# A change to a kernel

A Trainium2 kernel in raw Bass. Each change is traced through the code before it is run; then its result is given, and at the end why.

## The inputs

From the reference program:

~~~python
D_MODEL = 1024
BATCH = 1
SEQ = 128
DEPTH = 1
DEC_BATCH = 1
DEC_SEQ = 512
PAST_LEN = 128
GRID_W = 64
D_RNN = 1024
RNN_HEADS = 16
RNN_HB = D_RNN // RNN_HEADS
CONV_W = 4
RG_C = 8.0
D_POOL = 512
POOL_WINDOWS = (2, 4, 8, 16)
POOL_GROUPS = 4
POOL_GW = D_POOL // POOL_GROUPS
D_IN = 2 * D_RNN + D_POOL + 2 * D_MODEL
PEER_HEADS = 8
PEER_DKEY = 256
PEER_DHALF = PEER_DKEY // 2
N_KEYS = 128
N_EXPERTS = N_KEYS * N_KEYS
PEER_TOPK = 16
PEER_BLOCK = 128
EPS = 1e-6
POS_BASE = 10000.0
kernel_name = 'hybrid_rglru_pool_peer_flow_step'
_drawn_inputs = setup_inputs
def setup_inputs(seed: int = 0) -> dict:
    key = jax.random.key(seed)
    ks = jax.random.split(key, 32)
    f32 = jnp.float32
    def nrm(k, shape, scale):
        return jax.random.normal(k, shape, f32) * scale
    a8 = jax.random.uniform(ks[14], (DEPTH, 2, D_RNN), f32, 0.9, 0.999)
    sig = a8 ** (1.0 / RG_C)
    rg_lambda = jnp.log(sig) - jnp.log1p(-sig)
    return {
        'x_prompt': nrm(ks[0], (BATCH, SEQ, D_MODEL), 1.0),
        'x_sample': nrm(ks[1], (DEC_BATCH, DEC_SEQ, D_MODEL), 1.0),
        'state_rglru': nrm(ks[2], (DEC_BATCH, DEPTH, 2, D_RNN), 0.5),
        'c': nrm(ks[3], (DEC_BATCH, D_MODEL), 1.0),
        'c_ctx': nrm(ks[4], (D_MODEL,), 1.0),
        'norm1_g': 1.0 + nrm(ks[5], (DEPTH, D_MODEL), 0.02),
        'norm2_g': 1.0 + nrm(ks[6], (DEPTH, D_MODEL), 0.02),
        'w_mod': nrm(ks[7], (DEPTH, D_MODEL, 6 * D_MODEL), D_MODEL ** -0.5),
        'b_mod': nrm(ks[8], (DEPTH, 6 * D_MODEL), 0.01),
        'w_in': nrm(ks[9], (DEPTH, D_MODEL, D_IN), D_MODEL ** -0.5),
        'conv_w': nrm(ks[10], (DEPTH, CONV_W, D_RNN), CONV_W ** -0.5),
        'conv_b': nrm(ks[11], (DEPTH, D_RNN), 0.01),
        'rg_wa': nrm(ks[12], (DEPTH, 2, RNN_HEADS, RNN_HB, RNN_HB), RNN_HB ** -0.5),
        'rg_ba': nrm(ks[13], (DEPTH, 2, D_RNN), 0.01),
        'rg_wx': nrm(ks[15], (DEPTH, 2, RNN_HEADS, RNN_HB, RNN_HB), RNN_HB ** -0.5),
        'rg_bx': nrm(ks[16], (DEPTH, 2, D_RNN), 0.01),
        'rg_lambda': rg_lambda,
        'w_up_rnn': nrm(ks[17], (DEPTH, D_RNN, D_MODEL), D_RNN ** -0.5),
        'pool_w': nrm(ks[18], (DEPTH, POOL_GROUPS, POOL_GW, POOL_GW), POOL_GW ** -0.5),
        'pool_b': nrm(ks[19], (DEPTH, D_POOL), 0.01),
        'pool_scale': 1.0 + nrm(ks[20], (DEPTH, D_POOL), 0.02),
        'w_up_pool': nrm(ks[21], (DEPTH, D_POOL, D_MODEL), D_POOL ** -0.5),
        'w_o': nrm(ks[22], (DEPTH, D_MODEL, D_MODEL), D_MODEL ** -0.5),
        'peer_wq': nrm(ks[23], (DEPTH, D_MODEL, PEER_HEADS * PEER_DKEY), D_MODEL ** -0.5),
        'peer_keys': nrm(ks[24], (DEPTH, PEER_HEADS, 2, N_KEYS, PEER_DHALF), PEER_DHALF ** -0.5),
        'peer_u': nrm(ks[25], (DEPTH, N_EXPERTS, D_MODEL), D_MODEL ** -0.5),
        'peer_v': nrm(ks[26], (DEPTH, N_EXPERTS, D_MODEL), 1.0),
        'final_g': 1.0 + nrm(ks[27], (D_MODEL,), 0.02),
    }
def setup_inputs(seed=0):
    import zlib
    import numpy as np
    out = dict(_drawn_inputs(seed))
    spreads = {}
    factors = {'rg_ba': 32.162,
     'rg_bx': 16.334,
     'pool_b': 4.361,
     'pool_scale': 3.482,
     'final_g': 29.426,
     'conv_b': 2.73}
    for name, (base, spread) in spreads.items():
        noise = np.random.default_rng([zlib.crc32(name.encode()), seed]).standard_normal(out[name].shape)
        drawn = base * np.exp(spread * noise) if base else spread * noise
        out[name] = __import__('jax').numpy.asarray(drawn.astype(out[name].dtype))
    for name, factor in factors.items():
        out[name] = (out[name] * factor).astype(out[name].dtype)
    return out
~~~

## The kernel

This version passes the check below. Parts that the changes do not touch are left out, as marked.

~~~python
import concourse.bass as bass
from concourse import mybir
D = 1024
KC = D // 128
TA, TB = 128, 512
T = TA + TB
HALF = T // 2
NT = T // 128
HEADS, TOPK, NKEY = 8, 16, 128
SLOTS = HEADS * TOPK
EPS = 1e-6
RAW, SPL, SBANKS = 4, 2, 2
# ... lines 13 to 16 left out
PW = PADX + TA + PADX + TB + PADX
BIG = -3.0e38
UR = 4
V_N1, V_N2, V_BMOD, V_CW, V_CB, V_BA, V_BX, V_LAM, V_PB, V_PS, V_FG, V_ST, V_END = (
    0, 8, 16, 64, 96, 104, 120, 136, 152, 156, 160, 168, 184)
NB = 124
# ... lines 23 to 53 stand in the diff
G = {p: n for n, p in enumerate(products())}
POS = {p: n for n, p in enumerate(stream())}
def dram_block(name, m):
    if name == "mod":
        return m if m < 16 else 36 + 8 * ((m - 16) // 4) + 2 * ((m - 16) % 4) + 1
    base, step = {"xp": (16, 1), "xr": (20, 1), "yr": (28, 1), "ga": (36, 8), "upr": (38, 8), "gb": (40, 8),
                  "upp": (42, 8), "wo": (100, 1), "wq": (108, 1)}[name]
    return base + step * m
P_U = len(G)
P_V = P_U + NE
# ... lines 64 to 70 stand in the diff
    eng.sem_inc(settled, 1)
class Chain:
    def __init__(self, eng, sem, settled):
        self.eng, self.sem, self.settled, self.total, self.base, self.n, self.looping = eng, sem, settled, 0, 0, 0, False
# ... lines 75 to 85 left out
    def wait(self):
        if isinstance(self.base, int):
            self.eng.wait_ge(self.sem, self.base + self.n)
        else:
            hold(self.eng, self.sem, self.base + self.n, self.settled)
# ... lines 91 to 93 left out
def build(nc, xT, posT, cT, vecs_d, iota_d, invc_d, gw_d, pw_d, keys_d, wblk, ublk, u_tab, v_tab, ident_d, iota128_d, gel_d, gate_d, yT, st_out):
# ... lines 95 to 97 left out
    keep = []
    def sb(name, shape, dt=f32):
        g = nc.sbuf_tensor(name, shape, dt)
        t = g.__enter__()
        keep.append(g)
        return t
    def free_to(mark):
        while len(keep) > mark:
            keep.pop().__exit__(None, None, None)
# ... lines 107 to 110 left out
    pbHi = sb("pbHi", [128, 4, T], f32r)
    pbLo = sb("pbLo", [128, 4, T], f32r)
    raw = sb("raw", [128, RAW, D])
    wHi = sb("wHi", [128, SPL, D], f32r)
# ... lines 115 to 122 left out
    mod = sb("mod", [128, 48, 2])
# ... lines 124 to 129 left out
    halves_mark = len(keep)
# ... lines 131 to 134 left out
    free_to(halves_mark)
    hHi = sb("hHi", [128, KC, T], f32r)
    hLo = sb("hLo", [128, KC, T], f32r)
    stage_mark = len(keep)
    hs = sb("hs", [128, KC, T])
    sq = sb("sq", [128, 2, T])
    rstd = sb("rstd", [128, T])
    keys_mark = len(keep)
# ... lines 143 to 149 stand in the diff
    invc = sb("invc", [128, 4, T])
    px = sb("px", [128, PW])
    ps1 = sb("ps1", [128, PW])
    ps2 = sb("ps2", [128, PW])
    pooled = sb("pooled", [128, T])
    pyf = sb("pyf", [128, T])
    pbias = sb("pbias", [128, 4])
    free_to(rec_mark)
    xrp = sb("xrp", [128, 2, W + 3])
    xc = sb("xc", [128, 2, W])
    gr = [sb(f"gr{d}", [128, 2, WH]) for d in range(2)]
    gi = [sb(f"gi{d}", [128, 2, WH]) for d in range(2)]
# ... lines 162 to 172 stand in the diff
    S01 = sb("S01", [128, 4, NT * NKEY])
    v16 = sb("v16", [128, 2, 2, TOPK])
    i16 = sb("i16", [128, 2, 2, NT * TOPK], u32)
    cand = sb("cand", [128, TOPK * TOPK])
# ... lines 177 to 183 left out
    free_to(stage_mark)
# ... lines 185 to 190 left out
    late_mark = len(keep)
    S27 = sb("S27", [128, 12, NT * NKEY])
    free_to(late_mark)
# ... lines 194 to 203 left out
    P = [nc.psum_tensor(f"P{b}", [128, 2, 512], f32).__enter__() for b in range(4)]
    names = ("x_ld c_ld pos_ld small_ld keys_ld x_sv x_re tb_ready x_ready ones_ready csig_ready c_ready sq_done sq_used ms_ready std_ready norm_t "
             "hF_ready hi_ready lo_ready prod_done xpp_ready pooled_ready poolmm_done py_ready sp_e sp_ready "
             "conv_done gates_done sig_done gates_act dir_done a_ready merged_ready score_done S_ready "
             "head_done scm_ready exp_ready tr_done htok_ready e_ready row_free act_ready gel_ready acc_ready "
             "accT_done x3_ready y_ready y_st st_st st_ready dve_c act_c mod_ready pool_held dve_held "
             "w_hi act_held eg_ready gel_free bank_free gmm_done oh_ready sm_ready tr2_done wf_ready "
             "whi_ready wlo_ready crow_mm crow_ready crow_tr mod_read").split()
    gel_st = [sem(f"gel_st{j}") for j in range(2)]
    gate_st = [sem(f"gate_st{j}") for j in range(2)]
    gs_ld = [sem(f"gs_ld{j}") for j in range(4)]
    s = {n: sem(n) for n in names}
    raw_ld = [sem(f"raw_ld{j}") for j in range(RAW)]
    raw_used = [sem(f"raw_used{j}") for j in range(RAW)]
    psum_free = [sem(f"psum_free{j}") for j in range(4)]
    row_ld = [sem(f"row_ld{j}") for j in range(UR)]
    block = nc.Block().__enter__()
    crow = tb[0:2, :, :].rearrange("p k t -> p (k t)")[:, 0:16 * 128]
# ... lines 222 to 226 left out
    def used(eng, name, m):
        pos = POS[name, m]
        eng.wait_ge(raw_used[pos % RAW], pos // RAW - 3)
    def evicted(eng, name, m):
        g = G[name, m]
        eng.wait_ge(psum_free[g % 2], g // 2 + 1)
    def multiplied(eng, name, m):
        eng.wait_ge(s["prod_done"], G[name, m] + 1)
    x_save = gel_d.rearrange("n p t -> (n p t)")[0:128 * KC * T].rearrange("(p k t) -> p k t", p=128, k=KC)
# ... lines 236 to 239 left out
    def _(sp_):
# ... lines 241 to 243 left out
        for n, (name, m) in enumerate(stream()):
            if n == RAW:
                sp_.dma_start(x[:, :, :], xT).then_inc(s["x_ld"], 16)
                sp_.dma_start(hs[:, :, 0:TB], posT).then_inc(s["pos_ld"], 16)
            if n == 18:
# ... lines 249 to 255 stand in the diff
            if (name, m) == ("wo", 6):
                sp_.wait_ge(s["merged_ready"], KC)
                sp_.dma_start(keysT[:, :, :], keys_d).then_inc(s["keys_ld"], 16)
            j = n % RAW
            if RAW <= n < 16 + RAW:
                sp_.wait_ge(s["crow_mm"], (n - RAW) // 2 + 1)
            elif n >= RAW:
                sp_.wait_ge(raw_used[j], n // RAW - 4)
            kk = 512 if name == "upp" else D
            sp_.dma_start(raw[:, j, 0:kk], wblk[dram_block(name, m), :, 0:kk]).then_inc(raw_ld[j], 16)
        with sp_.Fori(0, NE // RAW) as i:
            for j in range(RAW):
                sp_.wait_ge(raw_used[j], i + B_U // RAW - 4)
                sp_.dma_start(raw[:, j, :], ublk[ds(i * RAW + j, 1), :, :].rearrange("a p n -> (a p) n")
                              ).then_inc(raw_ld[j], 16)
        def value_block(i, j):
            sp_.wait_ge(raw_used[j], i + B_V // RAW - 4)
            sp_.dma_start(raw[:, j, :], v_tab[ds(i * (RAW * 128) + j * 128, 128), :]).then_inc(raw_ld[j], 16)
# ... lines 274 to 281 left out
        for j in range(RAW):
# ... lines 283 to 286 left out
        for j in range(RAW):
            gate_block(0, j)
        with sp_.Fori(1, NE // RAW) as i:
            for j in range(RAW):
# ... lines 291 to 293 left out
        sp_.dma_start(st_out, stfin[:, :, :]).then_inc(s["st_st"], 16)
        sp_.wait_ge(s["y_ready"], KC)
        sp_.dma_start(yT, hs[:, :, :]).then_inc(s["y_st"], 16)
        sp_.wait_ge(s["st_st"], 16)
# ... lines 298 to 303 stand in the diff
            pool.tensor_tensor(wLo[:, g % 2, 0:kk], raw[:, r, 0:kk], wHi[:, g % 2, 0:kk].bitcast(f32),
                               ALU.subtract).then_inc(raw_used[r], 1)
        def low(i, prod, j):
            pool.wait_ge(s["w_hi"], i * 4 + (prod + j + 1))
# ... lines 308 to 313 stand in the diff
                low(i, P_U, j)
        def indices(i, base, n, g):
            pool.tensor_copy(Eg[:, g, 0:n], E[:, ds(i * (2 * n) + (base % SLOTS + g * n), n)]).then_inc(s["eg_ready"], 1)
# ... lines 317 to 337 left out
    def _(pe):
        def cols(t2, k, h):
            return t2[:, k, h * HALF:(h + 1) * HALF]
        def product(name, m, hi, lo, kk=KC, settled=None):
            g = G[name, m]
            used(pe, name, m)
            if g >= 2:
                pe.wait_ge(psum_free[g % 2], g // 2)
            for k in range(kk):
                st = (k == 0)
                if settled is not None:
                    pe.wait_ge(s["lo_ready"], settled + k + 1)
                for a, (w_, xs) in enumerate(((wHi, (hi, lo)), (wLo, (hi,)))):
                    for b, x_ in enumerate(xs):
                        for h in range(2):
                            last = nc.tensor.matmul(P[g % 2][:, h, 0:HALF], w_[:, g % 2, k * 128:(k + 1) * 128],
                                                    cols(x_, k, h), start=(st and a == 0 and b == 0),
                                                    stop=(k == kk - 1 and a == 1))
            last.then_inc(s["prod_done"], 1)
# ... lines 357 to 365 left out
        def modulation(m):
            n = POS["mod", m]
            pe.wait_ge(raw_ld[n % RAW], n // RAW * 16 + 16)
            for k in range(KC):
                last = nc.tensor.matmul(P[3][:, MODB(m), MODC + m * 2:MODC + m * 2 + 2], raw[:, n % RAW, k * 128:(k + 1) * 128],
                                        cvec[:, 2 * k:2 * k + 2], start=(k == 0), stop=(k == KC - 1))
            last.then_inc(raw_used[n % RAW], 1)
        def pool_matmul(m):
            pe.wait_ge(s["pooled_ready"], m + 1)
            if m > 0:
                pe.wait_ge(s["py_ready"], m)
            for h in range(2):
                last = nc.tensor.matmul(P[2][:, h, 0:HALF], poolw[:, m, :], pooled[:, h * HALF:(h + 1) * HALF],
                                        start=True, stop=True)
            last.then_inc(s["poolmm_done"], 1)
        def modulation_rows(r):
            a = 2 * r % RAW
            for j in (a, a + 1):
                pe.wait_ge(raw_ld[j], r // 2 * 16 + 16)
            for k in range(KC):
                last = nc.tensor.matmul(P[r // 4][0:2, r // 2 % 2, r % 2 * 256:r % 2 * 256 + 256]
                                        .rearrange("p (a n) -> p a n", a=2), cvec[:, 2 * k:2 * k + 2],
                                        raw[:, a:a + 2, k * 128:(k + 1) * 128], start=(k == 0), stop=(k == KC - 1))
            last.then_inc(s["crow_mm"], 1)
# ... lines 390 to 396 left out
        for half in range(2):
            pe.wait_ge(s["crow_ready"], half + 1)
            for m in range(8 * half, 8 * half + 8):
                last = nc.tensor.transpose(P[3][:, 1, MODC + m * 2:MODC + m * 2 + 2], crow[:, m * 128:(m + 1) * 128],
# ... lines 401 to 412 stand in the diff
            if m or d:
                pe.wait_ge(s["sig_done"], 2 * m + d)
            for kind in range(2):
                for h in range(2):
# ... lines 417 to 424 stand in the diff
                if n == 1:
                    gates(m, 1)
                if name == "upp":
# ... lines 428 to 458 stand in the diff
            if (i, j) == (0, 1):
                pe.wait_ge(s["mod_read"], 2)
            pr = 2 + j % 2
            if i * 4 + j >= 2:
                pe.wait_ge(s["S_ready"], i * 4 + j - 1)
            for t in range(NT):
                last = nc.tensor.matmul(P[pr][:, t // 4, (t % 4) * 128:(t % 4 + 1) * 128],
                                        qf[j % 2][:, t * 128:(t + 1) * 128],
# ... lines 467 to 473 stand in the diff
                    product("wq", i * 4 + j + 1, hHi, hLo)
                scores(i, j)
        pe.wait_ge(s["S_ready"], 16)
        for k in range(KC):
            last = nc.tensor.transpose(P[2][:, k // 4, (k % 4) * 128:(k % 4 + 1) * 128], hs[:, k, 0:TA], ident[:, :])
        last.then_inc(s["tr_done"], 1)
        pe.wait_ge(psum_free[0], N_PAIR)
        def expert_scores(i, n0, j):
            pe.wait_ge(raw_used[j], i + ((B_U + n0) // 4 - 3))
            pe.wait_ge(s["gel_free"], i * 4 + (n0 + j + 1))
            for k in range(KC):
                for a, (w_, xs) in enumerate(((wHi, (hHi, hLo)), (wLo, (hHi,)))):
                    for b, x_ in enumerate(xs):
                        last = nc.tensor.matmul(P[0][:, j % 2, :], w_[:, j % 2, k * 128:(k + 1) * 128],
                                                x_[:, k, TA:T], start=(k == 0 and a == 0 and b == 0),
# ... lines 489 to 494 left out
        for t in range(4):
            for dst, src in ((P[1][:, 0, :], keysel[:, 0, :]), (P[1][:, 1, :], keysel[:, 1, :]), (P[3][:, 0, :], SC)):
# ... lines 497 to 509 left out
        def values(i, j, first=False, final=False):
            pe.wait_ge(raw_used[j], i + (B_V // 4 - 3))
            pe.wait_ge(s["wlo_ready"], i * 4 + (j + 1))
# ... lines 513 to 534 left out
    def _(act):
        def actf(out, in_, f, **kw):
            return nc.scalar.activation(out, in_, f, **kw)
        def squares(n):
            for k in range(KC):
# ... lines 540 to 545 left out
                actf(sq[:, k % 2, :], x[:, k, :], ACT.Square).then_inc(s["sq_done"], 1)
        def split(g):
            name, m = products()[g]
            n, kk = POS[name, m], 512 if name == "upp" else D
            act.wait_ge(raw_ld[n % RAW], n // RAW * 16 + 16)
            if g >= 2:
                act.wait_ge(s["prod_done"], g - 1)
            actf(wHi[:, g % 2, 0:kk], raw[:, n % RAW, 0:kk], ACT.Copy).then_inc(s["w_hi"], 1)
        def w_hi(p, j, use, sl):
            act.wait_ge(raw_ld[j], use * 16 + 16)
            act.wait_ge(s["prod_done"], p - 1)
            actf(wHi[:, sl, :], raw[:, j, :], ACT.Copy).then_inc(s["w_hi"], 1)
        def his(n0, n, dst, src, ready, r0):
            with act.Fori(0, n) as k:
                act.wait_ge(ready, k + (r0 + 1))
                actf(dst[:, ds(k, 1), :], src[:, ds(k, 1), :], ACT.Copy).then_inc(s["hi_ready"], 1)
        def normed(n, scl, sh0):
            act.wait_ge(s["ms_ready"], n + 1)
            actf(rstd[:, :], rstd[:, :], ACT.Sqrt).then_inc(s["std_ready"], 1)
            if scl is None:
                return
            act.wait_ge(s["mod_ready"], n + 1)
            with act.Fori(0, KC) as k:
                act.wait_ge(s["norm_t"], k + (n * KC + 1))
                hk = hs[:, ds(k, 1), :].rearrange("p a n -> p (a n)")
                for g, (c0, c1) in enumerate(((0, TA), (TA, T))):
                    last = actf(hk[:, c0:c1], hk[:, c0:c1], ACT.Identity,
                                scale=scl[:, ds(k, 1), g:g + 1].rearrange("p a n -> p (a n)"),
                                bias=mod[:, ds(k + sh0, 1), g:g + 1].rearrange("p a n -> p (a n)"))
                last.then_inc(s["hF_ready"], 1)
                act.wait_ge(s["hF_ready"], k + (n * KC + 1))
                actf(hHi[:, ds(k, 1), :], hs[:, ds(k, 1), :], ACT.Copy).then_inc(s["hi_ready"], 1)
        act.sem_inc(s["gel_free"], 2)
        act.sem_inc(s["bank_free"], 2)
        act.wait_ge(s["c_ld"], 48)
        actf(csig[:, :], cvec[:, :], ACT.Sigmoid).then_inc(s["csig_ready"], 1)
        act.wait_ge(s["sp_e"], 1)
        actf(spt[:, 0, :], spt[:, 0, :], ACT.Exp).then_inc(s["act_c"], 1)
        act.wait_ge(s["x_ready"], 1)
# ... lines 585 to 605 stand in the diff
            act.wait_ge(s["py_ready"], m + 1)
            actf(pbHi[:, m, :], pyf[:, :], ACT.Copy).then_inc(s["hi_ready"], 1)
        def xr_out(m):
            g = G["xr", m]
            split(g + 2)
            multiplied(act, "xr", m)
            if m >= 2:
                act.wait_ge(s["conv_done"], m - 1)
            for (c0, c1, o) in ((0, TA, 2), (TA, HALF, 2 + GAP), (HALF, T, 2 + GAP)):
                h = c0 // HALF
                last = actf(xrp[:, m % 2, c0 + o:c1 + o], P[g % 2][:, h, c0 - h * HALF:c1 - h * HALF], ACT.Copy)
            last.then_inc(psum_free[g % 2], 1)
        def yr_out(m):
            g = G["yr", m]
            split(g + 2)
            multiplied(act, "yr", m)
            if m >= 2:
                act.wait_ge(s["a_ready"], m - 1)
            actf(halves(gy[:, m % 2, :]), P[g % 2][:, :, 0:HALF], ACT.Gelu_apprx_tanh).then_inc(psum_free[g % 2], 1)
        def gb_out(m):
            g = G["gb", m]
            split(g + 2)
            multiplied(act, "gb", m)
            if m >= 2:
                act.wait_ge(s["tb_ready"], m - 1)
            actf(halves(sgb[:, m % 2, :]), P[g % 2][:, :, 0:HALF], ACT.Sigmoid).then_inc(psum_free[g % 2], 1)
        def upp_out(m):
            g = G["upp", m]
# ... lines 634 to 651 stand in the diff
            around = beside(m)
            out_of(*around[0])
            sigs(m, 1)
            act.wait_ge(s["act_c"], 1 + 4 * m + 2)
            for d in range(2):
                actf(gr[d][:, :, :], gr[d][:, :, :], ACT.Tanh, scale=sp4[:, d * 8 + m:d * 8 + m + 1]
                     ).then_inc(s["act_c"], 1)
            act.wait_ge(s["act_c"], 1 + 4 * m + 4)
            for d in range(2):
# ... lines 661 to 684 stand in the diff
            if j < 14:
                split(G["wq", j] + 2)
            else:
                w_hi(G["wq", j] + 2, j % 2, B_U // RAW, j % 2)
            multiplied(act, "wq", j)
            if j >= 2:
                act.wait_ge(s["score_done"], j - 1)
            actf(qf[j % 2][:, :].rearrange("p (h n) -> p h n", h=2), P[j % 2][:, :, 0:HALF], ACT.Copy
                 ).then_inc(psum_free[j % 2], 1)
        def s_out(j):
            act.wait_ge(s["score_done"], j + 1)
            pr = 2 + j % 2
            S_ = S01[:, j, :] if j < 4 else S27[:, j - 4, :]
            actf(S_[:, 0:512], P[pr][:, 0, :], ACT.Copy)
            actf(S_[:, 512:640], P[pr][:, 1, 0:128], ACT.Copy).then_inc(s["S_ready"], 1)
# ... lines 700 to 705 left out
        actf(htok[:, :].rearrange("p (h n) -> p h n", h=2), P[2][:, :, :], ACT.Copy).then_inc(s["htok_ready"], 1)
        def gelu_out(i, n0, j):
# ... lines 708 to 713 left out
            actf(gel[:, h, :], P[0][:, h, :], ACT.Gelu_apprx_tanh).then_inc(s["gel_free"], 1)
# ... lines 715 to 723 left out
        actf(SC[:, :], SCm[:, :], ACT.Exp).then_inc(s["exp_ready"], 1)
        def gates_out(t, half, kept=False):
            if kept:
                act.wait_ge(gate_st[half], t * 16)
            elif not isinstance(t, int):
                act.wait_ge(gate_st[half], t * 16)
                act.sem_inc(s["act_held"], 1)
# ... lines 731 to 752 left out
        actf(wgt[:, :], actv[:, :], ACT.Gelu_apprx_tanh).then_inc(s["gel_ready"], 1)
        def value_halves(i, j):
# ... lines 755 to 758 left out
            actf(wfHi[:, j % 2, :], wf[:, j % 2, :], ACT.Copy).then_inc(s["whi_ready"], 1)
# ... lines 760 to 768 left out
    def _(dve):
        V = nc.vector
        ch = Chain(dve, s["dve_c"], s["dve_held"])
        def los(n0, n, dst, hi, src):
            with dve.Fori(0, n) as k:
                dve.wait_ge(s["hi_ready"], k + (n0 + 1))
                V.tensor_tensor(dst[:, ds(k, 1), :], src[:, ds(k, 1), :], hi[:, ds(k, 1), :].bitcast(f32),
                                ALU.subtract).then_inc(s["lo_ready"], 1)
        def mods(m0, cnt):
            if m0:
                used(dve, "mod", m0 + cnt - 1)
            else:
                dve.wait_ge(s["crow_tr"], 1)
            for g in range(2):
                ch.link(V.tensor_tensor(mod[:, m0:m0 + cnt, g], P[3][:, MODB(m0), MODC + 2 * m0 + g:MODC + 2 * (m0 + cnt):2],
                                        vecs[:, V_BMOD + m0:V_BMOD + m0 + cnt], ALU.add))
            ch.wait()
# ... lines 786 to 790 left out
        def inv_rms(n):
            dve.wait_ge(s["sq_used"], (n + 1) * KC)
            V.tensor_scalar(rstd[:, :].rearrange("p (h n) -> p h n", h=2), P[2][:, :, 0:HALF], 1.0 / D, EPS,
                            ALU.mult, ALU.add).then_inc(s["ms_ready"], 1)
# ... lines 795 to 804 left out
        V.tensor_tensor(cvec[:, :], cvec[:, :], csig[:, :], ALU.mult).then_inc(s["c_ready"], 1)
        dve.wait_ge(s["x_ld"], 16)
        dve.wait_ge(s["pos_ld"], 16)
        V.tensor_tensor(x[:, :, TA:T], x[:, :, TA:T], hs[:, :, 0:TB], ALU.add).then_inc(s["x_ready"], 1)
# ... lines 809 to 815 left out
        ch.step(V.tensor_scalar(z_, e_, 2.0, None, ALU.add))
        ch.step(V.reciprocal(z_, z_))
        ch.step(V.tensor_tensor(z_, z_, e_, ALU.mult))
        ch.step(V.tensor_tensor(z2, z_, z_, ALU.mult))
        ch.step(V.tensor_scalar(e_, z2, 1.0 / 17.0, 1.0 / 15.0, ALU.mult, ALU.add))
        for n in (13, 11, 9, 7, 5, 3, 1):
            ch.step(V.tensor_tensor(e_, e_, z2, ALU.mult))
            ch.step(V.tensor_scalar(e_, e_, 1.0 / n, None, ALU.add))
        ch.step(V.tensor_tensor(e_, e_, z_, ALU.mult))
        ch.step(V.tensor_scalar(z_, lam, -1.0, 0.0, ALU.mult, ALU.max))
        ch.step(V.scalar_tensor_tensor(out=sp[:, :], in0=e_, scalar=2.0, in1=z_, op0=ALU.mult, op1=ALU.add))
        V.tensor_scalar(sp4[:, :], sp[:, :], 4.0, None, ALU.mult).then_inc(s["sp_ready"], 1)
        V.tensor_tensor(pbias[:, :], vecs[:, V_PB:V_PB + 4], vecs[:, V_PS:V_PS + 4], ALU.mult)
        V.memset(px[:, :], 0.0).then_inc(s["xpp_ready"], 1)
        inv_rms(0)
        for half in range(2):
            dve.wait_ge(s["crow_mm"], 4 * half + 4)
            V.tensor_copy(crow[:, half * 1024:(half + 1) * 1024].rearrange("p (b n) -> p b n", b=2), P[half][0:2, :, :]
                          ).then_inc(s["crow_ready"], 1)
        mods(0, 16)
        scale(scl1, 8, V_N1, s["mod_ready"])
# ... lines 837 to 842 stand in the diff
            step = 0
            for lev in range(m + 1):
                a, b = (1, 0) if lev == 0 else (1 << (lev - 1), 1 << (lev - 1))
                if lev == 0:
                    ch.step(V.tensor_tensor(ps1[:, 1:PW], px[:, 0:PW - 1], px[:, 1:PW], ALU.add))
                    lo_, hi_ = 1, PW
                    src, dst = ps1, ps2
                else:
                    ch.step(V.tensor_tensor(dst[:, lo_ + a:hi_ - b], src[:, lo_:hi_ - a - b],
                                            src[:, lo_ + a + b:hi_], ALU.add))
# ... lines 853 to 856 left out
            for (c0, c1, o) in ((0, TA, PADX), (TA, T, 2 * PADX)):
                ch.link(V.tensor_tensor(pooled[:, c0:c1], src[:, c0 + o:c1 + o], invc[:, m, c0:c1], ALU.mult))
            ch.wait()
# ... lines 860 to 869 stand in the diff
            if m >= 2:
                dve.wait_ge(s["gates_done"], 2 * (m - 1))
            o = xc[:, m % 2, :]
            ch.step(V.tensor_scalar(o, xrp[:, m % 2, 0:W], col(V_CW + m), col(V_CB + m), ALU.mult, ALU.add))
            for k in range(1, 4):
                ins = V.scalar_tensor_tensor(out=o, in0=xrp[:, m % 2, k:k + W], scalar=col(V_CW + 8 * k + m), in1=o,
                                             op0=ALU.mult, op1=ALU.add)
# ... lines 877 to 881 left out
        def direction(m, d):
# ... lines 883 to 885 left out
            ch.step(V.tensor_scalar(gq[:, :], r, 1.0, None, ALU.add))
            ch.step(V.reciprocal(gq[:, :], gq[:, :]))
            ch.link(V.tensor_scalar(r, gq[:, :], 2.0, -1.0, ALU.mult, ALU.add))
            ch.link(V.tensor_tensor(i_, i_, xc[:, m % 2, :], ALU.mult))
            ch.step(V.scalar_tensor_tensor(out=t_, in0=t_, scalar=2.0, in1=gq[:, :], op0=ALU.mult, op1=ALU.mult))
            ch.step(V.tensor_tensor(t_, t_, i_, ALU.mult))
            h = hdir[d]
            for g, (c0, c1) in enumerate(((0, TA), (TA + GAP, TA + GAP + TB))):
                init = 0.0 if g == 0 else vecs[:, V_ST + d * 8 + m:V_ST + d * 8 + m + 1]
                if d == 0:
                    o_, a_, b_ = h[:, c0:c1], r[:, c0:c1], t_[:, c0:c1]
                elif c0 == 0:
                    o_, a_, b_ = h[:, c1 - 1::-1], r[:, c1 - 1::-1], t_[:, c1 - 1::-1]
                else:
                    o_, a_, b_ = h[:, c1 - 1:c0 - 1:-1], r[:, c1 - 1:c0 - 1:-1], t_[:, c1 - 1:c0 - 1:-1]
                last = V.tensor_tensor_scan(out=o_, data0=a_, data1=b_, initial=init, op0=ALU.mult, op1=ALU.add)
# ... lines 902 to 907 left out
        def pooled_gate(m):
            evicted(dve, "gb", m)
            evicted(dve, "upp", m)
            V.tensor_tensor(tb[:, m, :], tb[:, m, :], sgb[:, m % 2, :], ALU.mult).then_inc(s["tb_ready"], 1)
        conv(0)
# ... lines 913 to 918 stand in the diff
                last = V.tensor_tensor(hs[:, m, c0:c1], hdir[0][:, c0 + o:c1 + o], hdir[1][:, c0 + o:c1 + o], ALU.add)
# ... lines 920 to 942 stand in the diff
            pr = G["wo", m] % 2
            multiplied(dve, "wo", m)
            for (c0, c1, g) in ((0, TA, 0), (TA, HALF, 1), (HALF, T, 1)):
                h = c0 // HALF
                last = V.scalar_tensor_tensor(out=x[:, m, c0:c1], in0=P[pr][:, h, c0 - h * HALF:c1 - h * HALF],
                                              scalar=mod[:, 16 + m, g:g + 1], in1=x[:, m, c0:c1],
# ... lines 949 to 955 stand in the diff
        mods(40, 8)
        dve.sem_inc(s["mod_read"], 1)
        HC = NT * TOPK
        keysel4 = keysel[:, :, :].rearrange("p a (t s) -> p a t s", t=NT)
# ... lines 960 to 965 left out
        def search(now, before):
            if now is not None:
# ... lines 968 to 971 left out
            if before is not None:
# ... lines 973 to 976 left out
            if now is not None:
# ... lines 978 to 1017 left out
        before = None
# ... lines 1019 to 1032 left out
        V.scalar_tensor_tensor(out=E[:, :], in0=keysel[:, 0, 0:SLOTS], scalar=float(NKEY), in1=keysel[:, 1, 0:SLOTS],
                               op0=ALU.mult, op1=ALU.add).then_inc(s["e_ready"], 1)
# ... lines 1035 to 1039 left out
        dve.sem_inc(s["row_free"], UR)
# ... lines 1041 to 1049 left out
        def low(i, j):
            dve.wait_ge(s["w_hi"], i * 4 + (P_U + NE // 2 + j + 1))
# ... lines 1052 to 1083 left out
        def weigh(i, g):
# ... lines 1085 to 1087 left out
            V.scalar_tensor_tensor(out=a_, in0=rows[:, g % UR, :], scalar=wgt[:, ds(i * 4 + g, 1)], in1=a_,
                                   op0=ALU.mult, op1=ALU.add).then_inc(s["row_free"], 1)
        def expert_weights(i):
            for j in range(4):
# ... lines 1092 to 1099 left out
                dve.wait_ge(s["whi_ready"], i * 4 + (j + 1))
                V.tensor_tensor(wfLo[:, j % 2, :], wf[:, j % 2, :], wfHi[:, j % 2, :].bitcast(f32), ALU.subtract
                                ).then_inc(s["wlo_ready"], 1)
# ... lines 1103 to 1109 left out
        V.tensor_tensor(acc[:, :], acc[:, :], accB[:, :], ALU.add).then_inc(s["acc_ready"], 1)
# ... lines 1111 to 1121 left out
        with dve.Fori(0, KC) as k:
            V.scalar_tensor_tensor(out=hs[:, ds(k, 1), :].rearrange("p a n -> p (a n)"),
                                   in0=x[:, ds(k, 1), :].rearrange("p a n -> p (a n)"),
                                   scalar=vecs[:, ds(k + V_FG, 1)], in1=rstd[:, :],
                                   op0=ALU.mult, op1=ALU.mult).then_inc(s["y_ready"], 1)
# ... lines 1127 to 1180 left out
def kernel(**inputs):
# ... lines 1182 to 1187 left out
    args = [nc.dram_tensor("in_" + n, a.shape, f32, kind="ExternalInput").ap() for n, a in arrays.items()]
    args.append(nc.dram_tensor("gel_scratch", (NE, 128, TB), f32, kind="Internal").ap())
    args.append(nc.dram_tensor("gate_scratch", (NE, 128, TB), f32, kind="Internal").ap())
    args.append(nc.dram_tensor("yT", (128, KC, T), f32, kind="ExternalOutput").ap())
    args.append(nc.dram_tensor("st", (128, 2, KC), f32, kind="ExternalOutput").ap())
# ... lines 1193 to 1197 left out
~~~

## The check

Each version is built for the chip and then run in the instruction-level simulator with its race detector on. The run must end, and the outputs must be finite and agree with the reference within bounds. A version can fail by a data race, a semaphore race, a deadlock, NaN or inf, wrong values, a read of memory that it has not written, or a refusal by the build. The simulator fills memory that was never written with NaN and refuses most reads of bytes that still belong to an earlier tile. The race detector takes semaphore waits and drains, with what follows from them, as order. Queue order serves between TensorE's matmuls and transposes, except in the row-tile case below; on another engine it does not order a compute instruction's write after an earlier compute instruction's read, whatever the distance. It also counts as data races, when nothing orders them, two engines on one PSUM bank and 32-partition quadrant, reads included; two matmuls from different row tiles of one tiling mode into one bank and quadrant; and two Pool instructions in which different Q7 cores both read or both write the same 16 partitions, the cores being counted from each operand's start partition. A wait on an engine's compute instruction covers its earlier compute instructions. Most reads of SBUF or PSUM bytes last written under another tensor's name are refused, padding included.

## Change 1, to the kernel above

~~~diff
--- before.py
+++ after.py
@@ -23,31 +23,34 @@
 NE = 128
 B_U, B_V = NB, NB + NE
 def products():
-    out = [("xp", m) for m in range(4)] + [("xr", 0), ("yr", 0), ("xr", 1)]
+    out = [("xp", 0), ("yr", 0), ("xp", 1), ("yr", 1), ("xp", 2), ("gb", 0), ("xp", 3), ("gb", 1), ("xr", 0), ("xr", 1)]
     for m in range(KC):
         out += beside(m)
-    out += [("gb", KC - 1), ("upp", KC - 1), ("ga", 0), ("ga", 1)]
+    out += [("ga", m) for m in range(2, 6)]
     for m in range(KC):
         out.append(("upr", m))
-        if m + 2 < KC:
-            out.append(("ga", m + 2))
+        if m + 6 < KC:
+            out.append(("ga", m + 6))
     return out + [("wo", m) for m in range(KC)] + [("wq", m) for m in range(16)]
 def beside(m):
-    out = [("xr", m + 2)] if m + 2 < KC else []
-    out += [("yr", m + 1)] if m + 1 < KC else []
-    return out + ([("gb", m - 1), ("upp", m - 1)] if m else [])
+    if m == 0:
+        return [("xr", 2), ("ga", 0), ("ga", 1), ("upp", 0)]
+    if m < 6:
+        return [("xr", m + 2), ("yr", m + 1), ("gb", m + 1), ("upp", m)]
+    return [("yr", 7), ("gb", 7)] if m == 6 else [("upp", 6), ("upp", 7)]
 def after(name, m):
     if name == "ga":
-        return 16 + m
+        return [14 + m] if m >= 2 else []
     if name == "upr":
-        return 24 + m
-    return 32 + m if name == "wo" else None
+        return [22 + m]
+    if name == "wo":
+        return [30 + 2 * m, 31 + 2 * m] if m < 2 else [32 + m]
+    return []
 def stream():
     out = [("mod", m) for m in range(16)]
     for name, m in products():
         out.append((name, m))
-        if after(name, m) is not None:
-            out.append(("mod", after(name, m)))
+        out += [("mod", n) for n in after(name, m)]
         if (name, m) == ("wq", 1):
             out += [("mod", 40 + n) for n in range(8)]
     return out
@@ -64,7 +67,7 @@
 N_PAIR = P_U // 2
 MODC = 416
 def MODB(m):
-    return 0 if 32 <= m < 40 else 1
+    return 0 if 30 <= m < 40 else 1
 S_H1, S_PB, S_A, S_MG, S_H2, S_END = 0, 8, 12, 20, 28, 36
 def hold(eng, sem, value, settled):
     eng.wait_ge(sem, value)
@@ -143,7 +146,7 @@
     tb = sb("tb", [128, KC, T])
     gy = sb("gy", [128, 2, T])
     sgb = sb("sgb", [128, 2, T])
-    mix_mark = len(keep)
+    gw_mark = len(keep)
     gw = sb("gw", [128, 32, 128])
     poolw = sb("poolw", [128, 4, 128])
     rec_mark = len(keep)
@@ -162,11 +165,11 @@
     gs = [sb(f"gs{d}", [128, 2, WH]) for d in range(2)]
     gq = sb("gq", [128, W])
     hdir = [sb(f"hdir{d}", [128, W]) for d in range(2)]
-    free_to(mix_mark)
+    free_to(gw_mark)
+    sgaA = sb("sgaA", [128, 4, T])
     aHi = sb("aHi", [128, KC, T], f32r)
     aLo = sb("aLo", [128, KC, T], f32r)
-    sga = gy
-    tm1 = [sq[:, 0, :], sq[:, 1, :]]
+    sga = [sq[:, m % 2, :] if m < 2 or m >= 6 else sgaA[:, m - 2, :] for m in range(KC)]
     free_to(keys_mark)
     keysT = sb("keysT", [128, 16, NKEY])
     qf = [sq[:, 0, :], sq[:, 1, :]]
@@ -249,7 +252,7 @@
                 for dst, src in ((invc[:, :, :], invc_d), (poolw[:, :, :], pw_d), (gw[:, :, :], gw_d),
                                  (iota16[:, :], iota_d), (iota128[:, :], iota128_d)):
                     sp_.dma_start(dst, src).then_inc(s["small_ld"], 16)
-            if (name, m) == ("ga", 4):
+            if (name, m) == ("upr", 0):
                 multiplied(sp_, "upp", KC - 1)
                 sp_.wait_ge(s["x_sv"], 16)
                 sp_.dma_start(x[:, :, :], x_save).then_inc(s["x_re"], 16)
@@ -298,6 +301,10 @@
         sp_.wait_ge(s["y_st"], 16)
     @block.gpsimd
     def _(pool):
+        def high_of(name, m):
+            g, n = G[name, m], POS[name, m]
+            pool.wait_ge(raw_ld[n % RAW], n // RAW * 16 + 16)
+            pool.tensor_copy(wHi[:, g % 2, :], raw[:, n % RAW, :]).then_inc(s["w_hi"], 1)
         def low_of(name, m):
             g, r, kk = G[name, m], POS[name, m] % RAW, 512 if name == "upp" else D
             pool.wait_ge(s["w_hi"], g + 1)
@@ -308,6 +315,8 @@
             pool.tensor_tensor(wLo[:, j % 2, :], raw[:, j, :], wHi[:, j % 2, :].bitcast(f32),
                                ALU.subtract).then_inc(raw_used[j], 1)
         for name, m in products():
+            if G[name, m] < 2:
+                high_of(name, m)
             low_of(name, m)
         with pool.Fori(0, NE // 2 // 4) as i:
             for j in range(4):
@@ -401,12 +410,20 @@
                                            ident[0:2, 0:2])
         last.then_inc(s["crow_tr"], 1)
         product("xp", 0, hHi, hLo, settled=S_H1)
+        product("yr", 0, hHi, hLo)
         pe.wait_ge(s["small_ld"], 16 * NSMALL)
-        for m in range(1, 4):
-            product("xp", m, hHi, hLo)
-            pool_matmul(m - 1)
+        product("xp", 1, hHi, hLo)
+        pool_matmul(0)
+        product("yr", 1, hHi, hLo)
+        product("xp", 2, hHi, hLo)
+        pool_matmul(1)
+        product("gb", 0, hHi, hLo)
+        product("xp", 3, hHi, hLo)
+        pool_matmul(2)
+        product("gb", 1, hHi, hLo)
         product("xr", 0, hHi, hLo)
         pool_matmul(3)
+        product("xr", 1, hHi, hLo)
         def gates(m, d):
             if d == 0:
                 pe.wait_ge(s["conv_done"], m + 1)
@@ -417,8 +434,6 @@
                     last = nc.tensor.matmul(P[2 + kind][:, h, 0:WH], gw[:, (d * 2 + kind) * 8 + m, :],
                                             xc[:, m % 2, h * WH:(h + 1) * WH], start=True, stop=True)
             last.then_inc(s["gates_done"], 1)
-        product("yr", 0, hHi, hLo)
-        product("xr", 1, hHi, hLo)
         for m in range(KC):
             gates(m, 0)
             for n, (name, b) in enumerate(beside(m)):
@@ -428,31 +443,30 @@
                     product(name, b, pbHi, pbLo, 4)
                 else:
                     product(name, b, hHi, hLo)
-        product("gb", KC - 1, hHi, hLo)
-        product("upp", KC - 1, pbHi, pbLo, 4)
-        product("ga", 0, hHi, hLo)
-        pe.wait_ge(s["sig_done"], 2 * KC)
-        modulation(after("ga", 0))
-        product("ga", 1, hHi, hLo)
-        modulation(after("ga", 1))
+        def modulations(name, m):
+            for n in after(name, m):
+                modulation(n)
+        for m in range(2, 6):
+            product("ga", m, hHi, hLo)
+            if m == 2:
+                pe.wait_ge(s["sig_done"], 2 * KC)
+            modulations("ga", m)
         pe.wait_ge(s["lo_ready"], S_MG)
         for m in range(KC):
             product("upr", m, aHi, aLo)
-            modulation(after("upr", m))
-            if m + 2 < KC:
-                product("ga", m + 2, hHi, hLo)
-                modulation(after("ga", m + 2))
-        pe.wait_ge(s["lo_ready"], S_H2)
+            modulations("upr", m)
+            if m + 6 < KC:
+                product("ga", m + 6, hHi, hLo)
+                modulations("ga", m + 6)
         for m in range(KC):
-            product("wo", m, hHi, hLo)
-            modulation(after("wo", m))
+            product("wo", m, hHi, hLo, settled=S_MG if m == 0 else None)
+            modulations("wo", m)
             if m:
                 norm_part(1, m - 1)
         norm_part(1, KC - 1)
         pe.wait_ge(s["mod_read"], 1)
         for m in range(40, 48):
             modulation(m)
-        pe.wait_ge(s["lo_ready"], S_END)
         pe.wait_ge(s["keys_ld"], 16)
         def scores(i, j):
             evicted(pe, "wq", i * 4 + j)
@@ -467,7 +481,7 @@
                                         keysT[:, ds(i * 4 + j, 1), :].rearrange("p a n -> p (a n)"),
                                         start=True, stop=True)
             last.then_inc(s["score_done"], 1)
-        product("wq", 0, hHi, hLo)
+        product("wq", 0, hHi, hLo, settled=S_H2)
         for i in range(4):
             for j in range(4):
                 if i * 4 + j < 15:
@@ -585,21 +599,23 @@
         squares(0)
         normed(0, scl1, 0)
         act.dma_start(x_save, x[:, :, :]).then_inc(s["x_sv"], 16)
-        split(0)
-        split(1)
         def halves(t2):
             return t2.rearrange("p (h n) -> p h n", h=2)
-        for m in range(4):
+        def xp_out(m):
             split(G["xp", m] + 2)
             multiplied(act, "xp", m)
             if m >= 1:
                 act.wait_ge(s["pooled_ready"], m)
+            pr = G["xp", m] % 2
             for (c0, c1, o) in ((0, TA, PADX), (TA, HALF, 2 * PADX), (HALF, T, 2 * PADX)):
                 h = c0 // HALF
-                last = actf(px[:, c0 + o:c1 + o], P[m % 2][:, h, c0 - h * HALF:c1 - h * HALF], ACT.Copy)
-            last.then_inc(psum_free[m % 2], 1)
+                last = actf(px[:, c0 + o:c1 + o], P[pr][:, h, c0 - h * HALF:c1 - h * HALF], ACT.Copy)
+            last.then_inc(psum_free[pr], 1)
+        def pooled_out(m):
             if m == 0:
                 act.wait_ge(s["x_sv"], 16)
+            else:
+                act.wait_ge(s["lo_ready"], S_PB + m)
             act.wait_ge(s["poolmm_done"], m + 1)
             actf(halves(pyf[:, :]), P[2][:, :, 0:HALF], ACT.Identity,
                  scale=col(V_PS + m), bias=pbias[:, m:m + 1]).then_inc(s["py_ready"], 1)
@@ -634,18 +650,36 @@
             split(g + 2)
             multiplied(act, "upp", m)
             actf(halves(tb[:, m, :]), P[g % 2][:, :, 0:HALF], ACT.Copy).then_inc(psum_free[g % 2], 1)
+        def ga_out(m):
+            g = G["ga", m]
+            split(g + 2)
+            multiplied(act, "ga", m)
+            if m >= 6:
+                act.wait_ge(s["merged_ready"], m - 5)
+            actf(halves(sga[m]), P[g % 2][:, :, 0:HALF], ACT.Sigmoid).then_inc(psum_free[g % 2], 1)
         def out_of(name, m):
-            {"xr": xr_out, "yr": yr_out, "gb": gb_out, "upp": upp_out}[name](m)
+            {"xr": xr_out, "yr": yr_out, "gb": gb_out, "ga": ga_out, "upp": upp_out}[name](m)
         def sigs(m, d):
             act.wait_ge(s["gates_done"], 2 * m + d + 1)
             if m >= 1:
                 act.wait_ge(s["dir_done"], 2 * (m - 1) + d + 1)
             actf(gr[d][:, :, :], P[2][:, :, 0:WH], ACT.Sigmoid, bias=col(V_BA + d * 8 + m)).then_inc(s["act_c"], 1)
             actf(gi[d][:, :, :], P[3][:, :, 0:WH], ACT.Sigmoid, bias=col(V_BX + d * 8 + m)).then_inc(s["sig_done"], 1)
+        xp_out(0)
+        yr_out(0)
+        xp_out(1)
+        pooled_out(0)
+        yr_out(1)
+        xp_out(2)
+        pooled_out(1)
+        gb_out(0)
+        xp_out(3)
+        pooled_out(2)
+        gb_out(1)
+        pooled_out(3)
         act.wait_ge(s["sp_ready"], 1)
         act.wait_ge(s["xpp_ready"], 2)
         xr_out(0)
-        yr_out(0)
         xr_out(1)
         for m in range(KC):
             sigs(m, 0)
@@ -661,24 +695,24 @@
                 actf(gs[d][:, :, :], gr[d][:, :, :], ACT.Sqrt).then_inc(s["gates_act"], 1)
             for name, b in around[1:]:
                 out_of(name, b)
-        gb_out(KC - 1)
-        upp_out(KC - 1)
-        def ga_out(m):
-            g = G["ga", m]
-            split(g + 2)
-            multiplied(act, "ga", m)
-            if m >= 2:
-                act.wait_ge(s["merged_ready"], m - 1)
-            actf(halves(sga[:, m % 2, :]), P[g % 2][:, :, 0:HALF], ACT.Sigmoid).then_inc(psum_free[g % 2], 1)
-        act.wait_ge(s["a_ready"], KC)
-        ga_out(0)
-        his(S_A, KC, aHi, hs, s["a_ready"], 0)
-        ga_out(1)
+        for m in range(2, 6):
+            ga_out(m)
+            if m == 2:
+                act.wait_ge(s["a_ready"], KC)
+                for k in range(KC):
+                    actf(aHi[:, k, :], hs[:, k, :], ACT.Copy).then_inc(s["hi_ready"], 1)
+        def merged_hi(k):
+            act.wait_ge(s["merged_ready"], k + 1)
+            actf(hHi[:, k, :], hs[:, k, :], ACT.Copy).then_inc(s["hi_ready"], 1)
         for m in range(KC):
             split(G["upr", m] + 2)
-            if m + 2 < KC:
-                ga_out(m + 2)
-        his(S_MG, KC, hHi, hs, s["merged_ready"], 0)
+            if m + 6 < KC:
+                ga_out(m + 6)
+            if m >= 2:
+                multiplied(act, "ga", KC - 1)
+                merged_hi(m - 2)
+        merged_hi(KC - 2)
+        merged_hi(KC - 1)
         squares(1)
         normed(1, scl2, 24)
         def q_out(j):
@@ -837,6 +871,10 @@
         normed(0)
         los(S_H1, KC, hLo, hHi, hs)
         dve.wait_ge(s["small_ld"], 16 * NSMALL)
+        def pooled_low(m):
+            dve.wait_ge(s["hi_ready"], S_PB + m + 1)
+            V.tensor_tensor(pbLo[:, m, :], pyf[:, :], pbHi[:, m, :].bitcast(f32), ALU.subtract
+                            ).then_inc(s["lo_ready"], 1)
         for m in range(4):
             evicted(dve, "xp", m)
             src, dst = px, ps1
@@ -860,10 +898,10 @@
             for (c0, c1, o) in ((0, TA, PADX), (TA, T, 2 * PADX)):
                 last = V.tensor_tensor(pooled[:, c0:c1], pooled[:, c0:c1], px[:, c0 + o:c1 + o], ALU.subtract)
             last.then_inc(s["pooled_ready"], 1)
-            dve.wait_ge(s["hi_ready"], S_PB + m + 1)
-            V.tensor_tensor(pbLo[:, m, :], pyf[:, :], pbHi[:, m, :].bitcast(f32), ALU.subtract
-                            ).then_inc(s["lo_ready"], 1)
-            dve.wait_ge(s["lo_ready"], S_PB + m + 1)
+            if m >= 1:
+                pooled_low(m - 1)
+        pooled_low(3)
+        dve.wait_ge(s["lo_ready"], S_PB + 4)
         V.memset(xrp[:, :, :], 0.0).then_inc(s["xpp_ready"], 1)
         def conv(m):
             evicted(dve, "xr", m)
@@ -913,6 +951,8 @@
         for m in range(KC):
             if m + 1 < KC:
                 conv(m + 1)
+            if 1 <= m < 7:
+                pooled_gate(m - 1)
             for d in range(2):
                 direction(m, d)
             for (c0, c1, o) in ((0, TA, 0), (TA, T, GAP)):
@@ -920,23 +960,29 @@
             ch.step(last)
             evicted(dve, "yr", m)
             V.tensor_tensor(hs[:, m, :], hs[:, m, :], gy[:, m % 2, :], ALU.mult).then_inc(s["a_ready"], 1)
-            if m:
-                pooled_gate(m - 1)
         dve.wait_ge(s["a_ready"], KC)
         los(S_A, KC, aLo, aHi, hs)
+        pooled_gate(KC - 2)
         pooled_gate(KC - 1)
         dve.wait_ge(s["tb_ready"], KC)
+        dve.wait_ge(s["lo_ready"], S_MG)
+        def merged_low(k):
+            dve.wait_ge(s["hi_ready"], S_MG + k + 1)
+            V.tensor_tensor(hLo[:, k, :], hs[:, k, :], hHi[:, k, :].bitcast(f32), ALU.subtract
+                            ).then_inc(s["lo_ready"], 1)
         for m in range(KC):
             g = G["upr", m]
             evicted(dve, "ga", m)
             multiplied(dve, "upr", m)
-            V.tensor_tensor(tm1[m % 2].rearrange("p (h n) -> p h n", h=2), P[g % 2][:, :, 0:HALF],
-                            sga[:, m % 2, :].rearrange("p (h n) -> p h n", h=2), ALU.mult).then_inc(psum_free[g % 2], 1)
+            V.tensor_tensor(hs[:, m, :].rearrange("p (h n) -> p h n", h=2), P[g % 2][:, :, 0:HALF],
+                            sga[m].rearrange("p (h n) -> p h n", h=2), ALU.mult).then_inc(psum_free[g % 2], 1)
             evicted(dve, "upr", m)
-            V.tensor_tensor(hs[:, m, :], tm1[m % 2], tb[:, m, :], ALU.add).then_inc(s["merged_ready"], 1)
-        dve.wait_ge(s["merged_ready"], KC)
-        los(S_MG, KC, hLo, hHi, hs)
-        mods(16, 16)
+            V.tensor_tensor(hs[:, m, :], hs[:, m, :], tb[:, m, :], ALU.add).then_inc(s["merged_ready"], 1)
+            if m >= 3:
+                merged_low(m - 3)
+        for k in range(KC - 3, KC):
+            merged_low(k)
+        mods(16, 14)
         dve.sem_inc(s["mod_read"], 1)
         dve.wait_ge(s["x_re"], 16)
         for m in range(KC):
@@ -949,7 +995,7 @@
                                               op0=ALU.mult, op1=ALU.add)
             last.then_inc(psum_free[pr], 1)
         inv_rms(1)
-        mods(32, 8)
+        mods(30, 10)
         scale(scl2, 32, V_N2, s["mod_ready"])
         normed(1)
         los(S_H2, KC, hLo, hHi, hs)
~~~

### Trace

1. Hunks in diff order.
- `products`, `beside`, `after`, `stream`: a new product order, with `mod` blocks now listed per product.
- `MODB`: `mod` blocks 30 and 31 move to bank 0 of P[3].
- SBUF: `sgaA` is placed at `gw_mark` before `aHi`/`aLo`; `sga` becomes a list over `sq` and `sgaA`; `tm1` goes.
- SP: the reload of x moves to ("upr", 0).
- Pool: `high_of` writes `wHi` for g = 0 and 1 and increments `w_hi`.
- PE: new opening order, new `ga` order, `settled` waits on wo 0 and wq 0.
- ACT: `split(0)` and `split(1)` removed; `xp_out`, `pooled_out` and `merged_hi` added; `ga_out` moved ahead of `out_of` and changed.
- DVE: `pooled_low` delayed, `pooled_gate` moved, `merged_low` added, `mods(16, 14)` and `mods(30, 10)`.

2. Product numbers. xp0=0, yr0=1, xp1=2, yr1=3, xp2=4, gb0=5, xp3=6, gb1=7, xr0=8, xr1=9. `beside(0)` gives xr2=10, ga0=11, ga1=12, upp0=13. `beside(1..5)` gives four each, 14 to 33. yr7=34, gb7=35, upp6=36, upp7=37, ga2..5=38..41, upr0=42, ga6=43, upr1=44, ga7=45, upr2..7=46..51, wo=52..59, wq=60..75. That is 76 products; with 48 `mod` blocks the stream is 124 = `NB`. `wq` starts at an even number, so `P[j % 2]` in `q_out` is right. The numbering closes.

3. Mod blocks. ga2..5 give 16..19, upr0 gives 22, ga6 gives 20, upr1 gives 23, ga7 gives 21, upr2..7 give 24..29, wo0 gives 30 and 31, wo1 gives 32 and 33, wo2..7 give 34..39. PE issues them in this stream order. `mods(16, 14)` waits for block 29, the last one of bank 1 before the wo phase. Blocks 30..39 then go to bank 0 while DVE may read bank 1, so the two engines use different banks. `mods(30, 10)` reads bank 0 with `MODB(30)` = 0, and blocks 40..47 wait for `mod_read` 1. The first modulation follows `sig_done` 16, after all ACT reads of P[3] for gates. No conflict.

4. Pool's new writer. What keeps the increments of `w_hi` apart? Pool's queue for g = 0, 1 is:
 - wait `raw_ld` of pos 16; copy to `wHi[:, 0]`, `w_hi` +1;
 - `low_of(xp0)`: wait `w_hi` >= 1; subtract, `raw_used[0]` +1;
 - wait `raw_ld` of pos 17; copy to `wHi[:, 1]`, `w_hi` +1;
 - `low_of(yr0)`: `pool.wait_ge(s["w_hi"], g + 1)`, that is >= 2; subtract, `raw_used[1]` +1.
 
 ACT's first increment is now `split(2)` inside `xp_out(0)`. It waits for `raw_ld` of pos 18 and `act.wait_ge(s["prod_done"], g - 1)`, that is `prod_done` >= 1, which means product 0 only.

5. Does product 0 imply that Pool's second copy is over? `product("xp", 0, ..., settled=S_H1)` calls `used`: pos 16, slot 0, `raw_used[0]` >= 1. That increment comes from Pool's `low_of(xp0)`, which stands before the second copy in Pool's queue. Its `lo_ready` waits lead to DVE's `los`, then to ACT's `normed(0)`. None leads to Pool. `psum_free` is not waited for at g < 2.

6. Does `raw_ld` for pos 18 imply it? At SP, n = 18 lies in `RAW <= n < 16 + RAW`, so the slot is freed by `crow_mm` >= 8, a PE count from the row modulation. No `raw_used[1]` wait occurs by then: the first would be n = 21, `raw_used[1]` >= 1, later than n = 18. The DMA of pos 17 itself waits only for `crow_mm`. Hence ACT's increment for g = 2 and Pool's second copy are unordered.

7. Consequence. Pool's wait `w_hi` >= 2 can be met by its first copy plus ACT's `split(2)`, with the second copy unfinished, or by its own two copies. Pool is very likely ahead in time, since its copies depend only on early DMAs, but nothing waits for that. The later ACT increments are safe: `split(3)` needs product 1, which needs `raw_used[1]` from `low_of(yr0)`. Only the pair of the second Pool copy and `split(2)` is loose. Before the change all these increments came from ACT in queue order, so the exposure is new. On the loose order `low_of(yr0)` might also read unfinished `wHi[:, 1]`, which no wait then rules out; the Trainium skill's GPSIMD page asks for a semaphore wait where a later Pool instruction reads partitions that a different core wrote. For equal partitions the cores match, so the values are likely still right in the run.

8. Opening section. `pooled_out(m)` overwrites `pyf` after `lo_ready` >= S_PB + m, so DVE has read it. DVE calls `pooled_low(m-1)` after `pooled_ready` m+1; ACT reaches `pooled_out(0)` after `xp_out(1)`, whose wait is `pooled_ready` >= 1. PE issues `pool_matmul(1)` after xp2 and needs `py_ready` 1. ACT produces that after `xp_out(2)`, or before it, with no circle. `pooled`'s write guard is in left-out lines.

9. Recurrent loop. `gb_out(2)` waits for `tb_ready` 1 in the m = 1 group; `pooled_gate(0)` runs in DVE's m = 1 before the directions and needs upp0, from group 0. `gb_out(7)` needs `tb_ready` 6; `pooled_gate(5)` in m = 6 needs upp5 of group 5. `yr_out(m)` needs `a_ready` m-1, as in yr7 with `a_ready` 6 in group 6. No cycle.

10. SBUF overlays. `sgaA` takes 4·640·4 = 10240 bytes over `gw`, whose 16384 bytes PE stopped reading at gates(7, 1), before product 38 that `ga_out(2)` waits for. `aHi` is written only after `a_ready` 8. The total from `gw_mark` is 51200 bytes, below the span of `gw`, `poolw` and the recurrence buffers. ga0 and ga1 go to `sq`, whose norm readers ended before `ms_ready`; ga6 and ga7 wait for `merged_ready` 1 and 2. These close.

11. Merge. DVE overwrites `hs` only after `lo_ready` >= S_MG, so `aHi`/`aLo` are complete. `merged_hi(0)` follows `multiplied(act, "ga", 7)`, the last reader of the old `hHi`, and `merged_low` follows `hi_ready`. ACT at m = 2 waits for product 46 in `split(48)`, then `merged_ready` 1; PE needs no later ACT work for that. wo 0 waits per k with `settled=S_MG`, and wq 0 with S_H2; normed(1) overwrites `hHi` only after all norm parts, which follow the wo products. These close.

12. Weighing. The layouts, banks and the later schedule hold as far as printed. The fault is the shared count `w_hi`: Pool's second copy and ACT's `split(2)` are concurrent increments, and `low_of(yr0)`'s wait for 2 can be met by either. It exists on every schedule as a missing order, and it comes at the start of the kernel. A possible read of unfinished `wHi` follows from it but ranks second. The forecast is a semaphore race.

Verdict before the run: it fails with a semaphore race (chance of passing: 15 in 100).

### Result

The version failed with a semaphore race.

~~~text
SemaphoreRace: Activation (I-5987) increments semaphore 165:w_hi from 2 to 3 and is not ordered after Pool (I-486)'s wait for it >= 2, which can be met by Pool (I-484) (incremented it to 2) and also by this update: on hardware the wait may pass after either.
~~~

## Why change 1 failed

Another version passed the same check. Against the failing version:

~~~diff
--- before.py
+++ after.py
@@ -211,7 +211,7 @@
              "head_done scm_ready exp_ready tr_done htok_ready e_ready row_free act_ready gel_ready acc_ready "
              "accT_done x3_ready y_ready y_st st_st st_ready dve_c act_c mod_ready pool_held dve_held "
              "w_hi act_held eg_ready gel_free bank_free gmm_done oh_ready sm_ready tr2_done wf_ready "
-             "whi_ready wlo_ready crow_mm crow_ready crow_tr mod_read").split()
+             "whi_ready wlo_ready hi_first crow_mm crow_ready crow_tr mod_read").split()
     gel_st = [sem(f"gel_st{j}") for j in range(2)]
     gate_st = [sem(f"gate_st{j}") for j in range(2)]
     gs_ld = [sem(f"gs_ld{j}") for j in range(4)]
@@ -304,10 +304,13 @@
         def high_of(name, m):
             g, n = G[name, m], POS[name, m]
             pool.wait_ge(raw_ld[n % RAW], n // RAW * 16 + 16)
-            pool.tensor_copy(wHi[:, g % 2, :], raw[:, n % RAW, :]).then_inc(s["w_hi"], 1)
+            pool.tensor_copy(wHi[:, g % 2, :], raw[:, n % RAW, :]).then_inc(s["hi_first"], 1)
         def low_of(name, m):
             g, r, kk = G[name, m], POS[name, m] % RAW, 512 if name == "upp" else D
-            pool.wait_ge(s["w_hi"], g + 1)
+            if g < 2:
+                pool.wait_ge(s["hi_first"], g + 1)
+            else:
+                pool.wait_ge(s["w_hi"], g + 1)
             pool.tensor_tensor(wLo[:, g % 2, 0:kk], raw[:, r, 0:kk], wHi[:, g % 2, 0:kk].bitcast(f32),
                                ALU.subtract).then_inc(raw_used[r], 1)
         def low(i, prod, j):
@@ -589,6 +592,7 @@
                 last.then_inc(s["hF_ready"], 1)
                 act.wait_ge(s["hF_ready"], k + (n * KC + 1))
                 actf(hHi[:, ds(k, 1), :], hs[:, ds(k, 1), :], ACT.Copy).then_inc(s["hi_ready"], 1)
+        act.sem_inc(s["w_hi"], 2)
         act.sem_inc(s["gel_free"], 2)
         act.sem_inc(s["bank_free"], 2)
         act.wait_ge(s["c_ld"], 48)
~~~

`high_of` puts Pool's first two increments on `w_hi`, the counter ACT's `split` also raises. Pool's queue: copy for xp0 (1), `low_of`, copy for yr0 (2, I-484), then `low_of`'s `pool.wait_ge(s["w_hi"], g + 1)` for >= 2 (I-486). ACT's first `split`, g = 2 in `xp_out(0)`, waits only for `raw_ld` and `prod_done` >= 1. Product 0 needs `raw_used[0]` >= 1, which Pool gives before its second copy. So ACT's increment (2 to 3 in this run) is not ordered after the wait, and could instead supply its second count.

The rule behind the message: an update that can also meet a wait must be ordered after it, or after the increments that the wait counts. In the passing kernel `split(0)` and `split(1)` made these increments on ACT's own queue.

The repair cures it. Pool counts on `hi_first`, waited for when g < 2; `act.sem_inc(s["w_hi"], 2)` restores the offset, so later waits are >= g + 1, fed by ACT alone.

On a chip the wait could pass before the copy completes. The copy is already issued, and each core reads only partitions it wrote. The Trainium skill's GPSIMD page warns of different cores and does not settle this one, so harm is unclear (not run).

The trace in hindsight. Steps 4 to 7 decided it, naming the same wait for 2, Pool's second copy and ACT's `split(2)`. The numbers recount correctly: positions 16, 17 and 18, `crow_mm` >= 8, `raw_used[0]` >= 1, 76 products, 124 blocks. Step 8 is loose where it says that ACT gives `py_ready` 1 "after `xp_out(2)`, or before it": it comes from `pooled_out(0)`, which stands before `xp_out(2)` in ACT's queue. Step 8 left the write guard of `pooled` to left-out lines, and step 10's span comparison rests on `W` and `WH`, which are not printed. The pass of the repaired version settles those, and the merge order of step 11, for the simulator only. Step 7's second concern, the early read of `wHi[:, 1]`, is the same fault's effect; the passing version lacks it, since `hi_first` is raised by Pool alone. Its harm on a chip remains open.

To carry over. When some increments of a counted semaphore move to another engine, check for each wait at the handover that the other engine's next increment is ordered after that wait or after the increments that it counts; otherwise use a separate semaphore and restore the offset.
